# A change to a kernel

A Trainium2 kernel in raw Bass. Each change is traced through the code before it is run; then its result is given, and at the end why.

## The inputs

From the reference program:

~~~python
D_MODEL = 1024
BATCH = 1
SEQ = 256
DEPTH = 2
HG_HEADS = 4
HG_KDIM = 128
HG_VDIM = 128
HG_CHUNK = 64
ATT_GROUPS = ((128, 1), (512, 4), (2048, 16))
N_GROUPS = 3
ATT_HEADS = 4
ATT_DIM = 128
ROPE_THETA = 500000.0
ROPE_DIM = ATT_DIM // 4
D_FF = 4 * D_MODEL
EPS = 1e-6
HG_QK_W = HG_HEADS * HG_KDIM
HG_V_W = HG_HEADS * HG_VDIM
ATT_W = ATT_HEADS * ATT_DIM
ATT_QKV_W = 3 * N_GROUPS * ATT_W
SPLITS = (HG_QK_W, HG_QK_W, HG_V_W, HG_V_W, ATT_QKV_W, D_MODEL, D_MODEL)
N_IN = HG_QK_W + HG_QK_W + HG_V_W + HG_V_W + ATT_QKV_W + D_MODEL + D_MODEL
PLE_DIM = 256
HEAD_DIM = 64
DIFF_HEADS = 4
DIFF_QK = 2 * HEAD_DIM
DIFF_V = 2 * HEAD_DIM
FOX_HEADS = 4
FOX_DIM = HEAD_DIM
RET_HEADS = 4
RET_DIM = HEAD_DIM
WA = DIFF_HEADS * DIFF_V
WB = FOX_HEADS * FOX_DIM
WC = RET_HEADS * RET_DIM
MIX_WIDTH = WA + WB + WC
IN_SIZES = (DIFF_HEADS * DIFF_QK, DIFF_HEADS * DIFF_QK, WA, WB, WB, WB, FOX_HEADS, WC, WC, WC, WC)
IN_COLS = sum(IN_SIZES)
Q_BLOCK = 128
RET_CHUNK = 128
def setup_inputs(seed=0):
    out = dict(first_inputs(seed))
    for name, value in second_inputs(seed + 1).items():
        if name != "x":
            out[name + "_2"] = value
    return out
def setup_inputs(seed=0):
    import zlib
    import numpy as np
    out = dict(_drawn_inputs(seed))
    spreads = {}
    factors = {'ple_norm_2': 3.126, 'norm1_g': 3.14, 'hg_norm_g': 2.84, 'lambda_q2_2': 4.423}
    for name, (base, spread) in spreads.items():
        noise = np.random.default_rng([zlib.crc32(name.encode()), seed]).standard_normal(out[name].shape)
        drawn = base * np.exp(spread * noise) if base else spread * noise
        out[name] = __import__('jax').numpy.asarray(drawn.astype(out[name].dtype))
    for name, factor in factors.items():
        out[name] = (out[name] * factor).astype(out[name].dtype)
    return out
~~~

## The kernel

This version passes the check below. Parts that the changes do not touch are left out, as marked.

~~~python
import itertools
import numpy as np
import concourse.bass as bass
from concourse import mybir
from contextlib import ExitStack
F32 = mybir.dt.float32
F32R = mybir.dt.float32r
BF16 = mybir.dt.bfloat16
I8 = mybir.dt.int8
U32 = mybir.dt.uint32
ALU = mybir.AluOpType
ACT = mybir.ActivationFunctionType
AX = mybir.AxisListType
P = 128
T = 2
D = 1024
# ... lines 17 to 21 left out
FF2, FE, NE = 2816, 3584, 8
# ... lines 23 to 27 left out
    def at(self, *key):
        return self.sem, self.place[key]
    def inc(self, *key):
        assert self.keys[self.n] == key, (self.sem.name, self.keys[self.n], key)
        self.n += 1
        return self.sem, 1
# ... lines 34 to 38 left out
    def at(self, *key):
        return self.whole.at(self.name, *key)
    def inc(self, *key):
        return self.whole.inc(self.name, *key)
# ... lines 43 to 45 left out
    def inc(self):
        self.n += 1
        return self.sem, 1
    def now(self):
        return self.sem, self.n
class Lane:
    def __init__(self, pieces, split, late=False):
        self.pieces, self.split, self.late = pieces, split, late
        self.piece = self.cut = 0
# ... lines 55 to 68 left out
    def tick(self):
        for g in list(self.side):
            if next(g, "end") == "end":
                self.side.remove(g)
        self.rest()
# ... lines 74 to 79 left out
    def up(self, key, nk=2):
        for kp in range(nk):
            i = self.take((key, kp))
            for t in range(T):
                yield i, kp, t
                if t == 0 and self.fine:
                    self.tick()
            if kp < nk - 1:
                self.tick()
    def down(self, key, nk):
        for kp in range(nk):
            i = self.take((key, kp))
            yield i, kp
            self.tick()
    def soft(self, n, lc, beat, ready, score, turn, value):
        line, begun = [None] * (lc + 1), 0
        while begun < n or any(x is not None for x in line):
            done, turned = line[lc], line[lc - 1]
# ... lines 98 to 132 left out
def plan(dr):
# ... lines 134 to 136 left out
    def up(key, w, c0, n, K=D):
        for kp in range(K // 512):
            out.append(((key, kp), rows(w, kp, c0, n), 4, n))
    def down(key, w, r0, K):
        for kp in range(K // 256):
            out.append(((key, kp), w[r0 + kp * 256:r0 + kp * 256 + 256, :].rearrange("(k p) n -> p k n", p=P), 2, D))
    def mlp(key, gate, upw, dn, F):
        ng = -(-F // 512)
        for n in range(ng + 1):
            w = min(512, F - n * 512)
            if n < ng:
                if gate is not None:
                    up((key, "g", n), gate, n * 512, w)
                up((key, "u", n), upw, n * 512, w)
            if n:
                down((key, "d", n - 1), dn, (n - 1) * 512, min(512, F - (n - 1) * 512))
# ... lines 153 to 165 left out
        for kp in range(2):
# ... lines 167 to 186 left out
def program(nc, dr, cf, cb, ci, out):
    ctx = ExitStack()
    with ctx:
# ... lines 190 to 193 left out
        def sig(name, *keys):
            if len(keys) == 1 and isinstance(keys[0], list):
                return Sig(sem("s_" + name), keys[0])
            return Sig(sem("s_" + name), itertools.product(*[range(k) if isinstance(k, int) else k for k in keys]))
        PS = ctx.enter_context(nc.psum_tensor("PS", [P, 8, 512], F32))
# ... lines 199 to 201 left out
        XTH = sb("XTH", [P, 8, 256], F32R)
        XTL = sb("XTL", [P, 8, 256], F32R)
        HTH = sb("HTH", [P, 4, 256], F32R)
        HTL = sb("HTL", [P, 4, 256], F32R)
        RTH = sb("RTH", [P, 8, 8], F32R)
        RTL = sb("RTL", [P, 8, 8], F32R)
        X = sb("X", [P, T, D])
        XN = sb("XN", [P, T, D])
        AR = sb("AR", [P, 16384])
# ... lines 211 to 217 left out
        sm = sb("sm", [P, 256])
# ... lines 219 to 256 left out
        HM = ar(15360, 1024).rearrange("p (t n) -> p t n", t=2)
# ... lines 258 to 282 left out
        SGT = ar(2560, 2048).rearrange("p (t n) -> p t n", t=2)
# ... lines 284 to 302 left out
        G2 = ar(7168, 256).rearrange("p (t j) -> p t j", t=2)
        PC2 = ar(7424, 256).rearrange("p (t j) -> p t j", t=2)
        PT2 = ar(7680, 256)
        LB, OMB, lt = sm[:, 0:4], sm[:, 4:8], sm[:, 8:32]
# ... lines 307 to 312 stand in the diff
        for l in range(2):
            for key, ap, n in ((("n1", l), dr["norm1_g"], 8), (("n2", l), dr["norm2_g"], 8), (("nm", l), dr["norm_mix_2"], 8),
                               (("nf", l), dr["norm_ffn_2"], 8), (("pn", l), dr["ple_norm_2"], 8),
                               (("hb", l), dr["hg_lower_bounds"], 4), (("hn", l), dr["hg_norm_g"], 4),
                               (("sub", l), dr["diff_subln_2"], 1), (("rg", l), dr["ret_gn_2"], 2)):
                if key != ("n1", 0):
# ... lines 319 to 323 left out
        def gc(key, c=0, n=1):
            return G[:, rows[key][0] + c:rows[key][0] + c + n]
        PIECES = plan(dr)
        NP = len(PIECES)
        first, final = {}, {}
        for i, ((key, kp), _, _, _) in enumerate(PIECES):
# ... lines 330 to 337 left out
        wl = sig("wl", NP, 2)
        wdone = sig("wdone", NP)
        tops = {("m1", 0), ("m1", 1), ("m2", 0)}
        tdone = sig("tdone", [(i,) for key, i in sorted(final.items(), key=lambda x: x[1])
                              if key[0] != "moe" and (key[0] not in tops or key[1] != "d" or key[2] == (5 if key[0][0] == "m2" else 7))])
        def acc(key, t):
            return wdone.at(final[key]) if t else tdone.at(final[key])
# ... lines 345 to 360 left out
        rsd = sig("rsd", roots)
        mean = sig("mean", states[0] + states[1] + [("two", 1)] + tails[0] + tails[1])
        rs0 = sig("rs0", 1)
        xadd = sig("xadd", [(s, l, j, t) for s, l in (("o1", 0), ("m1", 0), ("o1", 1), ("m1", 1), ("o2", 0), ("m2", 0), ("pg", 0),
# ... lines 365 to 378 left out
        tasks = [(1, l, i) for l in range(2) for i in range(8)] + [(2, l, i) for l in range(2) for i in range(12)]
        att = [sig(x, tasks) for x in ("scored", "masked", "maxed", "exped", "turned", "copied", "valued")]
        (sc1, smk1, mx1, ex1, tr1a, pa1, pv1), (sc2, smk2, mx2, ex2, tr2, pa2, pv2) = ([x.part(b) for x in att] for b in (1, 2))
        tr1b, pd1 = (sig(x, [(l, i) for l in range(2) for i in range(4, 8)]) for x in ("tr1b", "pd1"))
# ... lines 383 to 391 stand in the diff
        e2 = sig("e2", 2, ("vf", "qkb", "qa", "ka", "va", "qkc", "vgc"), 2)
        H2X = ("qb", "kb", "qa", "ka", "qkc")
        hx2, q2h, q2v, rot2 = sig("hx2", 2, H2X, 2), sig("q2h", 2, H2X), sig("q2v", 2, H2X[:-1]), sig("rot2", 2, 2)
        rcp2, dp2 = sig("rcp2", 2, 12), sig("dp2", 2, range(4, 12))
# ... lines 396 to 431 left out
        def sync():
# ... lines 433 to 439 left out
            for cut in range(NP + 1):
# ... lines 441 to 443 left out
                if cut == moe_end + 1:
                    yield
                    i = 0
                    for e in range(NE):
                        for n in range(FE // 512):
                            cs = slice(n * 512, n * 512 + 512)
# ... lines 450 to 591 left out
        def tensor():
# ... lines 593 to 595 left out
            turned = [None] * 4
            def bank(b):
                if free[b] is not None:
                    pe.wait_ge(*free[b])
                    free[b] = None
# ... lines 601 to 604 left out
            def pair(o, lh, ll, c, a, b, k, start, stop, second=None, fresh=None):
                fresh = turned[c] if fresh is None else fresh
# ... lines 607 to 618 left out
                pe.wait_ge(*fresh[1])
# ... lines 620 to 630 left out
            def piece(i):
                _, _, nb, n = PIECES[i]
                return [f[:, i % WR, 0:nb * n].rearrange("p (k n) -> p k n", k=nb) for f in (WH, WL)]
            def blocks(w, c=slice(None)):
                return [w[:, k, c] for k in range(w.shape[1])]
            def group(key, n, nk=2, k0=0, banks=(4, 5)):
                for i, kp, t in lane.up(key, nk):
                    a, b = piece(i)
                    if t == 0:
                        pe.wait_ge(*wl.at(i, 0))
                    if kp == 0:
                        bank(banks[t])
                    for k in (0, 2):
                        if t == 0 and k == 2:
                            pe.wait_ge(*wl.at(i, 1))
                        m = pair(PS[:, banks[t], 0:n], *xt(t), (k0 + kp * 4 + k) // 2, blocks(a), blocks(b), k,
                                 kp == 0 and k == 0, kp == nk - 1 and k == 2)
                    if t == 1:
                        m.then_inc(*wdone.inc(i))
# ... lines 650 to 655 stand in the diff
                    pe.wait_ge(*wl.at(i, 0))
                    for j in range(2):
                        for t in range(T):
                            if begin and kp == 0:
                                bank(b0 + 2 * t + j)
                            js, ts = slice(j * 512, j * 512 + 512), slice(t * P, t * P + P)
                            m = pair(PS[:, b0 + 2 * t + j, :], lambda c: lh[:, c, ts], lambda c: ll[:, c, ts], kp, blocks(a, js),
                                     blocks(b, js), 0, begin and kp == 0, end and kp == nk - 1,
                                     wl.at(i, 1) if (j, t) == (0, 0) else None, fresh[kp] if fresh and (j, t) == (0, 0) else ())
                            if (j, t) == (1, 1):
                                m.then_inc(*wdone.inc(i))
                            elif (j, t) == (0, 1) and end and kp == nk - 1:
                                m.then_inc(*tdone.inc(i))
                            yield kp, j, t
            def half(key, src, h, ready, s0=None, nch=4, b0=6):
                s0 = 4 * h if s0 is None else s0
                for r in range(nch // 2):
                    if ready[r] is not None:
                        pe.wait_ge(*ready[r])
                    bank(b0 + r)
                    for c in range(2):
                        for t in range(T):
                            cc = s0 + 2 * r + c
                            m = pe.transpose(PS[:, b0 + r, c * 256 + t * P:c * 256 + t * P + P], src[:, t, cc * P:cc * P + P], ident)
                    m.then_inc(*tx.inc(*key, h, r))
                    free[b0 + r] = xl.at(*key, h, r)
                    if key[0] != "pt":
                        turned[2 * h + r] = xh.at(*key, h, r), xl.at(*key, h, r)
# ... lines 684 to 792 left out
            def mlp_turn(s, l, n):
                pe.wait_ge(*mu.at(s, l, n, 1))
                for r in range(1 if (s, n) == ("m2", 5) else 2):
                    bank(6 + r)
                    for c in range(2):
                        for t in range(T):
                            m = pe.transpose(PS[:, 6 + r, c * 256 + t * P:c * 256 + t * P + P],
                                             HM[:, t, (2 * r + c) * P:(2 * r + c) * P + P], ident)
# ... lines 801 to 830 stand in the diff
            pe.wait_ge(ld_i, 16)
            pe.wait_ge(ld_g0, 16)
            pe.transpose(PS[:, 7, 0:8], G0, ident[0:8, 0:8]).then_inc(*gt.inc(0))
            free[7] = gcol.at(0)
            half(("n1", 0), X, 0, ((ld_x, 16), None))
            for l in range(2):
# ... lines 837 to 868 left out
                for n in range(2):
                    for kp, t in group(("out1", l, n), 512):
                        if (n, kp, t) == (0, 0, 0):
                            half(("ny", l), XN, 1, (yy.at(l, 1, 1), None))
                        if (n, kp, t) == (1, 0, 1):
                            half(("n2", l), X, 0, (xadd.at("o1", l, 0, 1), None))
# ... lines 875 to 884 stand in the diff
                if dst_rot:
                    yield
                pe.wait_ge(*(rot2.at(l, 1) if dst_rot else e2.at(l, name, 1)))
                for b in range(2):
                    bank(6 + b)
# ... lines 890 to 921 left out
            def attend2(l):
# ... lines 923 to 926 left out
                def score(i):
                    kind, t, pr = place(i)
                    nk = (t + 1) * P
# ... lines 930 to 955 left out
                def value(i):
                    kind, t, pr = place(i)
# ... lines 958 to 1028 left out
            def experts():
# ... lines 1030 to 1171 left out
                down = [lane.take((("moe", "d", NE - 1, FE // 512 - 1), kp)) for kp in range(2)]
# ... lines 1173 to 1195 left out
            def fallback():
# ... lines 1197 to 1201 left out
                for e in range(NE):
# ... lines 1203 to 1217 left out
                    for n in range(FE // 512):
# ... lines 1219 to 1237 left out
                        for kp in range(2):
                            pe.wait_ge(ld_o[i % 2], 16 * (i // 2 + 1))
                            wb = WB[:, i % 2, :].rearrange("p (k n) -> p k n", k=2)
                            for j in range(2):
                                for k in range(2):
                                    m = pe.matmul(PS[:, 2 + j, :], HT2[:, 2 * kp + k, :], wb[:, k, j * 512:j * 512 + 512],
                                                  start=n == 0 and kp + k == 0, stop=n == FE // 512 - 1 and kp + k == 2,
                                                  skip_group_check=True)
# ... lines 1246 to 1255 left out
            for l in range(2):
# ... lines 1257 to 1300 left out
                for n in range(2):
# ... lines 1302 to 1304 left out
                    pe.wait_ge(*wl.at(i, 0))
                    for t in range(T):
                        bank(bk + t)
                        for k in (0, 2):
                            if (t, k) == (0, 2):
                                pe.wait_ge(*wl.at(i, 1))
# ... lines 1311 to 1313 left out
                    m.then_inc(*wdone.inc(i))
# ... lines 1315 to 1319 left out
                for n in range(2):
# ... lines 1321 to 1323 left out
                    pe.wait_ge(*wl.at(i, 0))
                    for t in range(T):
                        for k in (0, 2):
                            if (t, k) == (0, 2):
                                pe.wait_ge(*wl.at(i, 1))
                            m = pair(PS[:, bk + t, :], *xt(t), 2 + k // 2, blocks(a), blocks(b), k, False, k == 2)
                        if t == 0:
                            m.then_inc(*tdone.inc(i))
                        else:
                            m.then_inc(*wdone.inc(i))
                        if (n, t) == (1, 0):
                            half(("nf", l), X, 0, (xadd.at("o2", l, 0, 1), None))
# ... lines 1336 to 1342 stand in the diff
                half(("pn", 0), X, 0, (xadd.at("m2", 0, 0, 1), None))
                pe.wait_ge(*xl.at("pt", 0, 0, 0))
                for kp, j, t in group_down(("pp", 0), 1, PTH, PTL, True, True):
                    pass
                for n in range(2):
                    for kp, t in group(("pg", 0, n), 512):
# ... lines 1349 to 1360 left out
            for t in range(T):
                bank(t)
                for kp, i in enumerate(last):
                    a, b = piece(i)
                    if t == 0:
                        pe.wait_ge(*wl.at(i, 0))
                    for k in range(4):
                        kk = kp * 4 + k
                        if (t, k) == (0, 2):
                            pe.wait_ge(*wl.at(i, 1))
                        m = mm3(PS[:, t, :], XTH[:, kk, t * P:t * P + P], XTL[:, kk, t * P:t * P + P], a[:, k, :], b[:, k, :],
                                kk == 0, kk == 7)
                    if t:
                        m.then_inc(*wdone.inc(i))
                    elif kp:
                        m.then_inc(*tdone.inc(i))
        def scalar():
# ... lines 1378 to 1389 left out
            def half(key, h, gains, hi=XTH, nch=4, b0=6):
                for r in range(nch // 2):
                    d0, pv = 4 * h + 2 * r, PS[:, b0 + r, :].rearrange("p (c m) -> p c m", c=2)
                    act.wait_ge(*tx.at(*key, h, r))
                    if gains[2 * r] is None:
                        act.copy(hi[:, d0:d0 + 2, :], pv).then_inc(*xh.inc(*key, h, r))
                    else:
                        act.activation(hi[:, d0, :], pv[:, 0, :], ACT.Copy, scale=gains[2 * r])
                        act.activation(hi[:, d0 + 1, :], pv[:, 1, :], ACT.Copy, scale=gains[2 * r + 1]).then_inc(*xh.inc(*key, h, r))
            def gain4(key, h):
                return [gc(key, 4 * h + c) for c in range(4)]
            def norm(key, x0, x1):
                for t, x in enumerate((x0, x1)):
                    if x is not None:
                        act.wait_ge(*x)
                    m = act.activation(XN[:, t, :], X[:, t, :], ACT.Square, scale=D ** -0.5, accum_out=ss[:, t:t + 1])
                m.then_inc(*ssq.inc(*key))
# ... lines 1407 to 1437 left out
            def hgrn(l):
# ... lines 1439 to 1442 left out
                for t in range(T):
# ... lines 1444 to 1446 left out
                    act.activation(SG[:, 0:512], PS[:, 2 + t, :], ACT.Square, scale=P ** -0.5).then_inc(*hsq.inc(l, t))
                    yield
                lane.flags.add(("hgrn", l))
            def plain(l, g, o, fn):
                for t in range(T):
                    act.wait_ge(*acc(("in1", l, g), t))
                    act.activation(o[t], PS[:, 4 + t, :], fn, scale=rs[:, t:t + 1]).then_inc(*ev1.inc(l, g, t))
            def attend1(l):
                def score(i):
                    b, t, h, nk = i % 2, i // 4, i % 4, 3 * P * (i // 4 + 1)
                    act.wait_ge(*mx1.at(l, i))
                    act.activation(SC[:, b, 0:nk], SC[:, b, 0:nk], ACT.Exp, scale=-1.0, bias=sm[:, 48 + 4 * b:49 + 4 * b],
                                   accum_out=sm[:, 64 + 4 * t + h:65 + 4 * t + h]).then_inc(*ex1.inc(l, i))
                def turn(i):
                    n = 512 if i >= 4 else 384
                    act.wait_ge(*tr1a.at(l, i))
                    act.copy(PT[:, i % 2, 0:n], PS[:, 6, 0:n]).then_inc(*pa1.inc(l, i))
                return lane.soft(8, 1, True, lambda i: True, score, turn, lambda i: None)
            def mlp_turn(s, l, n):
# ... lines 1466 to 1500 stand in the diff
            def second_params():
                for _ in range(8):
                    yield
                act.wait_ge(*lama.at(0))
# ... lines 1505 to 1507 left out
                act.copy(RTH[:, :, :], RT[:, :].rearrange("p (c e) -> p c e", c=8)).then_inc(*rth.inc(0))
            for l in range(2):
                for g in range(17):
# ... lines 1511 to 1531 left out
                    else:
                        cs = slice((g - 13) % 2 * 512, (g - 13) % 2 * 512 + 512)
# ... lines 1534 to 1558 left out
                for n in range(2):
                    for i, kp, t in lane.up(("out1", l, n)):
                        if (n, kp, t) == (0, 0, 0):
                            half(("ny", l), 1, [None] * 4)
                        if (n, kp, t) == (1, 0, 1):
# ... lines 1564 to 1573 stand in the diff
                    act.wait_ge(*xadd.at("m1", 1, 1, 1))
                    act.activation(NJ[2 * t], X[:, t, :], ACT.Square, scale=D ** -0.5, accum_out=ss[:, t:t + 1])
                    m = act.activation(NJ[2 * t + 1], XN[:, t, :], ACT.Square, scale=D ** -0.5, accum_out=q2[:, t:t + 1])
                m.then_inc(*n2q.inc(0))
            def qk_task(l, name, to, rot=False):
                for t in range(T):
                    act.wait_ge(*acc(("in2", l, name), t))
                    act.mul(ZT2[:, t, :], PS[:, (2 if name == "qa" else 4) + t, :], rs[:, t:t + 1]).then_inc(*e2.inc(l, name, t))
# ... lines 1582 to 1592 left out
            def fox_gate(l):
                for t in range(T):
                    act.wait_ge(*acc(("in2", l, "vf"), t))
                    if t == 0:
                        act.wait_ge(*(rsd.at("nm", 1) if l else rs0.at(0)))
                    act.mul(VB[:, t, :], PS[:, 4 + t, 0:256], rs[:, t:t + 1]).then_inc(*e2.inc(l, "vf", t))
# ... lines 1599 to 1604 left out
            def qkb_task(l):
                for t in range(T):
                    act.wait_ge(*acc(("in2", l, "qkb"), t))
# ... lines 1608 to 1652 left out
            def retention(l):
# ... lines 1654 to 1657 left out
                act.activation(q3, MIX[:, :, 768:1024].rearrange("p t (h d) -> p t h d", h=4), ACT.Square,
                               scale=0.125).then_inc(*rsq.inc(l))
# ... lines 1660 to 1753 left out
            for l in range(2):
# ... lines 1755 to 1803 left out
                    half(("pt", 1), 0, [None] * 2, PTH, 2, b0=0)
                for n in range(2):
                    lane.take((("out2", l, n), 1))
                    if n == 1:
# ... lines 1808 to 1814 stand in the diff
                half(("pn", 0), 0, gain4(("pn", 0), 0))
                for _ in lane.down(("pp", 0), 1):
                    pass
                for n in range(2):
                    for i, kp, t in lane.up(("pg", 0, n)):
# ... lines 1820 to 1824 left out
                    for t in range(T):
                        act.wait_ge(*acc(("pg", 0, n), t))
                        if (n, t) == (0, 0):
                            act.wait_ge(*rsd.at("pn", 0))
                        act.activation(SGT[:, t, n * 512:n * 512 + 512], PS[:, 4 + t, :], ACT.Sigmoid,
                                       scale=rs[:, t:t + 1]).then_inc(*pgs.inc(0, n, t))
            def gate(n, t):
                act.wait_ge(*acc(("pg", 1, n), t))
                if (n, t) == (0, 0):
                    act.wait_ge(*rsd.at("pn", 1))
                act.activation(SGT[:, t, n * 512:n * 512 + 512], PS[:, (6, 0)[n] + t, :], ACT.Sigmoid,
                               scale=rs[:, t:t + 1]).then_inc(*pgs.inc(1, n, t))
            def squares(n, t):
                cs = slice(n * 512, n * 512 + 512)
                act.wait_ge(*xadd.at("pg", 1, n, t))
# ... lines 1840 to 1861 left out
        def vector():
# ... lines 1863 to 1871 left out
            def half(key, h, gains, hi=XTH, lo=XTL, nch=4, b0=6):
                for r in range(nch // 2):
                    d0, pv = 4 * h + 2 * r, PS[:, b0 + r, :].rearrange("p (c m) -> p c m", c=2)
                    dve.wait_ge(*xh.at(*key, h, r))
                    if gains[2 * r] is None:
                        m = dve.tensor_tensor(lo[:, d0:d0 + 2, :], pv, hi[:, d0:d0 + 2, :].bitcast(F32), ALU.subtract)
                    else:
                        for c in range(2):
                            m = dve.scalar_tensor_tensor(out=lo[:, d0 + c, :], in0=pv[:, c, :], scalar=gains[2 * r + c],
                                                         in1=hi[:, d0 + c, :].bitcast(F32), op0=ALU.mult, op1=ALU.subtract)
                    m.then_inc(*xl.inc(*key, h, r))
            def gain4(key, h):
                return [gc(key, 4 * h + c) for c in range(4)]
# ... lines 1885 to 1991 left out
            def attend1(l):
                def score(i):
# ... lines 1994 to 2007 left out
                    dve.tensor_reduce(mx, s2, AX.X, ALU.min).then_inc(*mx1.inc(l, i))
# ... lines 2009 to 2012 left out
                def value(i):
                    t, h = i // 4, i % 4
                    if h == 3:
# ... lines 2016 to 2018 left out
                        dve.wait_ge(*own.now())
# ... lines 2020 to 2024 left out
            def mlp_turn(s, l, n):
                for r in range(1 if (s, n) == ("m2", 5) else 2):
                    dve.wait_ge(*mth.at(s, l, n, r))
                    dve.tensor_tensor(HTL[:, 2 * r:2 * r + 2, :], PS[:, 6 + r, :].rearrange("p (c m) -> p c m", c=2),
                                      HTH[:, 2 * r:2 * r + 2, :].bitcast(F32), ALU.subtract).then_inc(*mtl.inc(s, l, n, r))
            def add_x(s, l, dkey, j):
                for t in range(T):
# ... lines 2032 to 2056 stand in the diff
                        lane.tick()
                    else:
                        mlp_turn(s, l, n - 1)
                    if n:
                        nk = min(512, F - (n - 1) * 512) // 256
# ... lines 2062 to 2069 stand in the diff
            half(("n1", 0), 0, gain4(("n1", 0), 0))
            def second_params():
                for _ in range(8):
                    yield
                dve.wait_ge(ld_m, N_LDM)
                for l in range(2):
                    for j in range(2):
                        dve.tensor_tensor(LQ[:, l, 2 * j, :], LQ[:, l, 2 * j, :], LQ[:, l, 2 * j + 1, :], ALU.mult).then_inc(*own.inc())
                        dve.wait_ge(*own.now())
# ... lines 2079 to 2087 left out
                dve.tensor_tensor(RTL[:, :, :], RT[:, :].rearrange("p (c e) -> p c e", c=8), RTH[:, :, :].bitcast(F32),
                                  ALU.subtract).then_inc(*rtl.inc(0))
            def times_gain(j):
                js = slice(j * 512, j * 512 + 512)
                for t in range(T):
                    if t == 0:
                        dve.wait_ge(*xadd.at("m1", 1, j, 1))
                    m = dve.tensor_tensor(XN[:, t, js], X[:, t, js], GB1[:, js], ALU.mult)
                m.then_inc(*tg.inc(j))
            def first_of_two():
# ... lines 2098 to 2113 left out
            for l in range(2):
# ... lines 2115 to 2141 left out
                for n in range(2):
                    for t in range(T):
# ... lines 2144 to 2146 left out
                        dve.wait_ge(*acc(("bra", l, n), t))
                        dve.tensor_tensor(o, PS[:, (4, 0)[n] + t, :], o, ALU.mult).then_inc(*bra.inc(l, n, t))
                for n in range(2):
                    for _ in lane.up(("brb", l, n), 1):
                        pass
                    for t in range(T):
# ... lines 2153 to 2155 left out
                        dve.wait_ge(*acc(("brb", l, n), t))
                        dve.tensor_tensor(z, PS[:, (2, 4)[n] + t, :], z, ALU.mult).then_inc(*own.inc())
                        dve.wait_ge(*own.now())
                        dve.tensor_tensor(o, o, z, ALU.add).then_inc(*yy.inc(l, n, t))
                half(("ny", l), 0, [None] * 4)
                for n in range(2):
                    for i, kp, t in lane.up(("out1", l, n)):
                        if (n, kp, t) == (0, 0, 0):
                            half(("ny", l), 1, [None] * 4)
                        if (n, kp, t) == (1, 0, 1):
                            half(("n2", l), 0, gain4(("n2", l), 0))
                    for t in range(T):
                        xo = X[:, t, n * 512:n * 512 + 512]
                        dve.wait_ge(*acc(("out1", l, n), t))
# ... lines 2170 to 2179 stand in the diff
                if rot:
                    yield
                else:
                    dve.wait_ge(*hx2.at(l, name, 1))
# ... lines 2184 to 2186 left out
            def fox_gate(l):
# ... lines 2188 to 2196 left out
                dve.wait_ge(*own.now())
# ... lines 2198 to 2200 left out
                dve.wait_ge(*own.now())
# ... lines 2202 to 2205 left out
                dve.tensor_tensor(y, x, z, ALU.subtract).then_inc(*lf.inc(l))
# ... lines 2207 to 2234 left out
            def attend2(l):
# ... lines 2236 to 2239 left out
                def score(i):
                    kind, t, _ = place(i)
                    b, nk = i % 4, (t + 1) * P
# ... lines 2243 to 2257 left out
                def turn(i):
                    kind, _, _ = place(i)
# ... lines 2260 to 2268 left out
                def value(i):
                    kind, t, pr = place(i)
# ... lines 2271 to 2332 left out
            def experts():
# ... lines 2334 to 2339 left out
                mx, f8, oh, o1 = (te(sm[:, o:o + 16]) for o in (152, 168, 184, 228))
# ... lines 2341 to 2482 left out
                for j in range(2):
                    for t in range(T):
                        xo = X[:, t, j * 512:j * 512 + 512]
# ... lines 2486 to 2490 left out
            def fallback():
                dve.wait_ge(*wl.at(moe_end - 1, 1))
                for e in range(NE):
# ... lines 2494 to 2510 left out
                    for t in range(T):
                        for j in range(2):
                            xo = X[:, t, j * 512:j * 512 + 512]
# ... lines 2514 to 2516 left out
            for l in range(2):
# ... lines 2518 to 2562 left out
                for n in range(2):
                    lane.take((("out2", l, n), 1))
                    for t in range(T):
                        if (n, t) == (1, 0):
                            half(("nf", l), 0, gain4(("nf", l), 0))
                        xo = X[:, t, n * 512:n * 512 + 512]
                        dve.wait_ge(*acc(("out2", l, n), t))
# ... lines 2570 to 2576 stand in the diff
                half(("pn", 0), 0, gain4(("pn", 0), 0))
                for _ in lane.down(("pp", 0), 1):
                    pass
                for n in range(2):
                    for i, kp, t in lane.up(("pg", 0, n)):
# ... lines 2582 to 2585 left out
                    for t in range(T):
                        sg, xo = SGT[:, t, n * 512:n * 512 + 512], X[:, t, n * 512:n * 512 + 512]
                        if t == 0:
                            dve.wait_ge(*acc(("pp", 0), n))
# ... lines 2590 to 2592 left out
                        dve.tensor_tensor(xo, xo, sg, ALU.add).then_inc(*xadd.inc("pg", 0, n, t))
            def add_gated(n, t):
                cs = slice(n * 512, n * 512 + 512)
                sg, xo = SGT[:, t, cs], X[:, t, cs]
# ... lines 2597 to 2601 left out
                dve.tensor_tensor(xo, xo, sg, ALU.add).then_inc(*xadd.inc("pg", 1, n, t))
                if (n, t) == (0, 0):
                    dve.wait_ge(ld_f2, 16)
                dve.wait_ge(*xadd.at("pg", 1, n, t))
# ... lines 2606 to 2679 left out
def kernel(**inputs):
# ... lines 2681 to 2688 left out
    cs = []
    for name, a in zip(("cf", "cb", "ci"), constants()):
        arrays[f"const_{name}"] = a
        cs.append(nc.dram_tensor(f"const_{name}", a.shape, mybir.dt.from_np(a.dtype), kind="ExternalInput").ap())
# ... lines 2693 to 2696 left out
~~~

## The check

Each version is built for the chip and then run in the instruction-level simulator with its race detector on. The run must end, and the outputs must be finite and agree with the reference within bounds. A version can fail by a data race, a semaphore race, a deadlock, NaN or inf, wrong values, a read of memory that it has not written, or a refusal by the build. The simulator fills memory that was never written with NaN and refuses most reads of bytes that still belong to an earlier tile.

## Change 1, to the kernel above

~~~diff
--- before.py
+++ after.py
@@ -307,6 +307,7 @@
         ss, rs, r4 = sm[:, 32:34], sm[:, 34:36], sm[:, 40:44]
         NLAM, lp, LF = sm[:, 80:82], sm[:, 84:88], sm[:, 88:136]
         r8 = sm[:, 200:208].rearrange("p (t h) -> p t h", t=2)
+        rr = sm[:, 250:252]
         q2, r2, r1 = sm[:, 208:210], sm[:, 210:212], sm[:, 212:214]
         s4 = sm[:, 216:220].rearrange("p (t n) -> p t n", t=2)
         rows, gains_in = {}, []
@@ -383,9 +384,9 @@
         oad = sig("oad", 2, 2)
         zsa, zsb, bra, yy = sig("zsa", 2), sig("zsb", 2), sig("bra", 2, 2, 2), sig("yy", 2, 2, 2)
         MLP = [("m1", 0, n) for n in range(8)] + [("m1", 1, n) for n in range(8)] + [("m2", 0, n) for n in range(6)]
+        MLPR = [k + (r,) for k in MLP for r in range(1 if k == ("m2", 0, 5) else 2)]
         mr, mu = sig("mr", [k + (t,) for k in MLP for t in range(T)]), sig("mu", [k + (t,) for k in MLP for t in range(T)])
-        MLPR = [k + (r,) for k in MLP for r in range(1 if k == ("m2", 0, 5) else 2)]
-        mt, mth, mtl = sig("mt", MLPR), sig("mth", MLPR), sig("mtl", MLPR)
+        mt, mth, mtl = sig("mt", [k for k in MLPR if k[0] == "m2"]), sig("mth", MLPR), sig("mtl", MLPR)
         tg, n2q = sig("tg", 2), sig("n2q", 1)
         par_a, par_v = sig("par_a", [("lame", 0), ("rth", 0)]), sig("par_v", [("lama", 0), ("lamd", 0), ("rtl", 0)])
         (lame, rth), (lama, lamd, rtl) = (par_a.part(x) for x in ("lame", "rth")), (par_v.part(x) for x in ("lama", "lamd", "rtl"))
@@ -650,6 +651,42 @@
                     elif kp == nk - 1:
                         m.then_inc(*tdone.inc(i))
                     yield kp, t
+            def group_turned(key):
+                for i, kp, t in lane.up(key):
+                    a, b = (blocks(w) for w in piece(i))
+                    o = [PS[:, 4 + t, s * 256:s * 256 + 256] for s in range(2)]
+                    cs = [slice((2 * t + s) * P, (2 * t + s) * P + P) for s in range(2)]
+                    if t == 0:
+                        pe.wait_ge(*wl.at(i, 0))
+                    if kp == 0:
+                        bank(4 + t)
+                    for k in (0, 2):
+                        if t == 0 and k == 2:
+                            pe.wait_ge(*wl.at(i, 1))
+                        c, start, stop = (kp * 4 + k) // 2, kp == 0 and k == 0, kp == 1 and k == 2
+                        fresh = turned[c]
+                        if fresh is not None:
+                            pe.wait_ge(*fresh[0])
+                        for s in range(2):
+                            for d in range(2):
+                                h = XTH[:, 2 * c + d, :]
+                                pe.matmul(o[s], a[k + d][:, cs[s]], h, start=start and s + d == 0, stop=False, skip_group_check=True)
+                                if fresh is None:
+                                    m = pe.matmul(o[s], a[k + d][:, cs[s]], XTL[:, 2 * c + d, :], start=False, stop=False,
+                                                  skip_group_check=True)
+                                m = pe.matmul(o[s], b[k + d][:, cs[s]], h, start=False, stop=stop and d == 1, skip_group_check=True)
+                        if fresh is not None:
+                            pe.wait_ge(*fresh[1])
+                            turned[c] = None
+                            for s in range(2):
+                                for d in range(2):
+                                    m = pe.matmul(o[s], a[k + d][:, cs[s]], XTL[:, 2 * c + d, :], start=False, stop=stop and d == 1,
+                                                  skip_group_check=True)
+                    if t == 1:
+                        m.then_inc(*wdone.inc(i))
+                    elif kp == 1:
+                        m.then_inc(*tdone.inc(i))
+                    yield kp, t
             def group_down(key, nk, lh, ll, begin, end, b0=0, fresh=None):
                 for i, kp in lane.down(key, nk):
                     a, b = piece(i)
@@ -801,30 +838,45 @@
                     m.then_inc(*mt.inc(s, l, n, r))
                     free[6 + r] = mtl.at(s, l, n, r)
                 return [(mth.at(s, l, n, r), mtl.at(s, l, n, r)) for r in range(1 if (s, n) == ("m2", 5) else 2)]
-            def mlp(s, l, F, norm, start):
+            def mlp1(l, start):
+                s, ng = "m1", 8
+                key = (s, l)
+                for n in range(ng + 1):
+                    if n < ng:
+                        for kp, t in group_turned((key, "u", n)):
+                            if (n, kp, t) == (0, 0, 0):
+                                half(("n2", l), X, 1, (xadd.at("o1", l, 1, 1), None))
+                        free[4], free[5] = (mu.at(s, l, n, t) for t in range(T))
+                        lane.tick()
+                    if n:
+                        ht = [(mth.at(s, l, n - 1, r), mtl.at(s, l, n - 1, r)) for r in range(2)]
+                        for kp, j, t in group_down((key, "d", n - 1), 2, HTH, HTL, n == 1, n == ng, 0, ht):
+                            if n == ng and (kp, j, t) == (1, 1, 0):
+                                start()
+                for t in range(T):
+                    for j in range(2):
+                        free[2 * t + j] = xadd.at(s, l, j, t)
+            def mlp(s, l, F, norm):
                 key, ng = (s, l), -(-F // 512)
                 for n in range(ng + 1):
                     if n < ng:
-                        kind = "u" if s == "m1" else "g"
-                        for kp, t in group((key, kind, n), min(512, F - n * 512)):
+                        for kp, t in group((key, "g", n), min(512, F - n * 512)):
                             if (n, kp, t) == (0, 0, 0):
                                 half(norm, X, 1, (xadd.at("o" + s[1], l, 1, 1), None))
                             if n and (kp, t) == (0, 1):
                                 ht = mlp_turn(s, l, n - 1)
-                        free[4], free[5] = ((mu if s == "m1" else mr).at(s, l, n, t) for t in range(T))
-                        if s == "m2":
-                            lane.tick()
-                            for kp, t in group((key, "u", n), min(512, F - n * 512)):
-                                pass
-                            free[4], free[5] = (mu.at(s, l, n, t) for t in range(T))
+                        free[4], free[5] = (mr.at(s, l, n, t) for t in range(T))
+                        lane.tick()
+                        for kp, t in group((key, "u", n), min(512, F - n * 512)):
+                            pass
+                        free[4], free[5] = (mu.at(s, l, n, t) for t in range(T))
                         lane.tick()
                     else:
                         ht = mlp_turn(s, l, n - 1)
                     if n:
                         nk = min(512, F - (n - 1) * 512) // 256
                         for kp, j, t in group_down((key, "d", n - 1), nk, HTH, HTL, n == 1, n == ng, 0, ht):
-                            if n == ng and (kp, j, t) == (nk - 1, 1, 0) and start is not None:
-                                start()
+                            pass
                 for t in range(T):
                     for j in range(2):
                         free[2 * t + j] = xadd.at(s, l, j, t)
@@ -875,10 +927,10 @@
                     free[4], free[5] = xadd.at("o1", l, n, 0), xadd.at("o1", l, n, 1)
                     lane.tick()
                 if l == 0:
-                    mlp("m1", l, 4096, ("n2", l), lambda: half(("n1", 1), X, 0, (xadd.at("m1", 0, 0, 1), None)))
+                    mlp1(l, lambda: half(("n1", 1), X, 0, (xadd.at("m1", 0, 0, 1), None)))
                 else:
                     lane.side.append(iter(range(9)))
-                    mlp("m1", l, 4096, ("n2", l), lambda: half(("nm", 0), XN, 0, (tg.at(0), None)))
+                    mlp1(l, lambda: half(("nm", 0), XN, 0, (tg.at(0), None)))
             def qk_task(l, name, dst_rot):
                 yield
                 yield
@@ -1336,7 +1388,7 @@
                         free[bk + t] = xadd.at("o2", l, n, t)
                 if l == 0:
                     lane.side.append(ple_turn())
-                    mlp("m2", 0, FF2, ("nf", 0), None)
+                    mlp("m2", 0, FF2, ("nf", 0))
                 else:
                     yield from experts()
                     continue
@@ -1466,35 +1518,61 @@
                 for r in range(1 if (s, n) == ("m2", 5) else 2):
                     act.wait_ge(*mt.at(s, l, n, r))
                     act.copy(HTH[:, 2 * r:2 * r + 2, :], PS[:, 6 + r, :].rearrange("p (c m) -> p c m", c=2)).then_inc(*mth.inc(s, l, n, r))
-            def mlp(s, l, F, nkey, start):
+            def high(l, n, r):
+                if n:
+                    act.wait_ge(*wdone.at(first[(("m1", l), "d", n - 1)] + r))
+                act.wait_ge(*mu.at("m1", l, n, r))
+                act.copy(HTH[:, 2 * r:2 * r + 2, :], HM[:, r, :].rearrange("p (c m) -> p c m", c=2)).then_inc(*mth.inc("m1", l, n, r))
+            def mlp1(l, start):
+                nkey, key, ng = ("n2", l), ("m1", l), 8
+                for n in range(ng + 1):
+                    if n < ng:
+                        for i, kp, t in lane.up((key, "u", n)):
+                            if (n, kp, t) == (0, 0, 0):
+                                half(nkey, 1, gain4(nkey, 1))
+                                norm(nkey, xadd.at("o1", l, 1, 1), None)
+                            if n and (kp, t) == (0, 0):
+                                if n == 1:
+                                    high(l, 0, 0)
+                                high(l, n - 1, 1)
+                        for t in range(T):
+                            act.wait_ge(*acc((key, "u", n), t))
+                            act.activation(HM[:, t, :], PS[:, 4 + t, :], ACT.Relu).then_inc(*mr.inc("m1", l, n, t))
+                        lane.tick()
+                    if n:
+                        for i, kp in lane.down((key, "d", n - 1), 2):
+                            if n < ng and kp == 1:
+                                high(l, n, 0)
+                            if n == ng and kp == 0:
+                                high(l, n - 1, 1)
+                            if n == ng and kp == 1:
+                                start()
+            def mlp(s, l, F, nkey):
                 key, ng = (s, l), -(-F // 512)
                 for n in range(ng + 1):
                     w = min(512, F - n * 512)
                     if n < ng:
-                        kind, fn = ("u", ACT.Relu) if s == "m1" else ("g", ACT.Silu)
-                        for i, kp, t in lane.up((key, kind, n)):
+                        for i, kp, t in lane.up((key, "g", n)):
                             if (n, kp, t) == (0, 0, 0):
                                 half(nkey, 1, gain4(nkey, 1))
                                 norm(nkey, xadd.at("o" + s[1], l, 1, 1), None)
                             if n and (kp, t) == (0, 1):
                                 mlp_turn(s, l, n - 1)
                         for t in range(T):
-                            act.wait_ge(*acc((key, kind, n), t))
+                            act.wait_ge(*acc((key, "g", n), t))
                             if (n, t) == (0, 0):
                                 act.wait_ge(*rsd.at(*nkey))
-                            act.activation(HM[:, t, 0:w], PS[:, 4 + t, 0:w], fn, scale=rs[:, t:t + 1]).then_inc(*mr.inc(s, l, n, t))
-                        if s == "m2":
-                            lane.tick()
-                            for i, kp, t in lane.up((key, "u", n)):
-                                pass
+                            act.activation(HM[:, t, 0:w], PS[:, 4 + t, 0:w], ACT.Silu, scale=rs[:, t:t + 1]).then_inc(*mr.inc(s, l, n, t))
+                        lane.tick()
+                        for i, kp, t in lane.up((key, "u", n)):
+                            pass
                         lane.tick()
                     else:
                         mlp_turn(s, l, n - 1)
                     if n:
                         nk = min(512, F - (n - 1) * 512) // 256
                         for i, kp in lane.down((key, "d", n - 1), nk):
-                            if n == ng and kp == nk - 1 and start is not None:
-                                start()
+                            pass
             act.dma_start(G0, dr["norm1_g"][0].rearrange("(c p) -> c p", p=P)).then_inc(ld_g0, 16)
             act.wait_ge(*gcol.at(0))
             half(("n1", 0), 0, gain4(("n1", 0), 0))
@@ -1564,10 +1642,10 @@
                             half(("n2", l), 0, gain4(("n2", l), 0))
                     lane.tick()
                 if l == 0:
-                    mlp("m1", l, 4096, ("n2", l), lambda: half(("n1", 1), 0, gain4(("n1", 1), 0)))
+                    mlp1(l, lambda: half(("n1", 1), 0, gain4(("n1", 1), 0)))
                 else:
                     lane.side.append(second_params())
-                    mlp("m1", l, 4096, ("n2", l), lambda: half(("nm", 0), 0, gain4(("nm", 0), 0)))
+                    mlp1(l, lambda: half(("nm", 0), 0, gain4(("nm", 0), 0)))
             def two_norms():
                 half(("nm", 0), 1, gain4(("nm", 0), 1))
                 for t in range(T):
@@ -1808,7 +1886,7 @@
                         half(("nf", l), 0, gain4(("nf", l), 0))
                 if l == 0:
                     lane.side.append(ple_turn())
-                    mlp("m2", 0, FF2, ("nf", 0), None)
+                    mlp("m2", 0, FF2, ("nf", 0))
                 else:
                     yield from experts()
                     continue
@@ -2032,25 +2110,61 @@
                     xo = X[:, t, j * 512:j * 512 + 512]
                     if t == 0:
                         dve.wait_ge(*acc(dkey, j))
-                    dve.tensor_tensor(xo, PS[:, 2 * t + j, :], xo, ALU.add).then_inc(*xadd.inc(s, l, j, t))
-            def mlp(s, l, F, nkey, start):
+                    if s == "m1":
+                        dve.scalar_tensor_tensor(out=xo, in0=PS[:, 2 * t + j, :], scalar=rr[:, t:t + 1], in1=xo, op0=ALU.mult,
+                                                 op1=ALU.add).then_inc(*xadd.inc(s, l, j, t))
+                    else:
+                        dve.tensor_tensor(xo, PS[:, 2 * t + j, :], xo, ALU.add).then_inc(*xadd.inc(s, l, j, t))
+            def low(l, n, r):
+                dve.wait_ge(*mth.at("m1", l, n, r))
+                dve.tensor_tensor(HTL[:, 2 * r:2 * r + 2, :], HM[:, r, :].rearrange("p (c m) -> p c m", c=2),
+                                  HTH[:, 2 * r:2 * r + 2, :].bitcast(F32), ALU.subtract).then_inc(*mtl.inc("m1", l, n, r))
+            def mlp1(l, start):
+                nkey, key, ng = ("n2", l), ("m1", l), 8
+                for n in range(ng + 1):
+                    if n < ng:
+                        for i, kp, t in lane.up((key, "u", n)):
+                            if (n, kp, t) == (0, 0, 0):
+                                half(nkey, 1, gain4(nkey, 1))
+                            if n and (kp, t) == (0, 0):
+                                if n == 1:
+                                    low(l, 0, 0)
+                                low(l, n - 1, 1)
+                        for t in range(T):
+                            dve.wait_ge(*mr.at("m1", l, n, t))
+                            dve.tensor_tensor(HM[:, t, :], PS[:, 4 + t, :], HM[:, t, :], ALU.mult).then_inc(*mu.inc("m1", l, n, t))
+                        if n == 1:
+                            dve.wait_ge(*rsd.at(*nkey))
+                            dve.tensor_tensor(rr, rs, rs, ALU.mult).then_inc(*own.inc())
+                            squared = own.now()
+                        lane.tick()
+                    if n:
+                        for i, kp in lane.down((key, "d", n - 1), 2):
+                            if n < ng and kp == 1:
+                                low(l, n, 0)
+                            if n == ng and kp == 0:
+                                low(l, n - 1, 1)
+                            if n == ng and kp == 1:
+                                dve.wait_ge(*squared)
+                                add_x("m1", l, (key, "d", n - 1), 0)
+                                start()
+                add_x("m1", l, (key, "d", ng - 1), 1)
+            def mlp(s, l, F, nkey):
                 key, ng = (s, l), -(-F // 512)
                 for n in range(ng + 1):
                     w = min(512, F - n * 512)
                     if n < ng:
-                        for i, kp, t in lane.up((key, "u" if s == "m1" else "g", n)):
+                        for i, kp, t in lane.up((key, "g", n)):
                             if (n, kp, t) == (0, 0, 0):
                                 half(nkey, 1, gain4(nkey, 1))
                             if n and (kp, t) == (0, 1):
                                 mlp_turn(s, l, n - 1)
-                        if s == "m2":
-                            lane.tick()
-                            for i, kp, t in lane.up((key, "u", n)):
-                                pass
+                        lane.tick()
+                        for i, kp, t in lane.up((key, "u", n)):
+                            pass
                         for t in range(T):
                             hm_ = HM[:, t, 0:w]
-                            if s == "m2":
-                                dve.wait_ge(*acc((key, "u", n), t))
+                            dve.wait_ge(*acc((key, "u", n), t))
                             dve.wait_ge(*mr.at(s, l, n, t))
                             dve.scalar_tensor_tensor(out=hm_, in0=PS[:, 4 + t, 0:w], scalar=rs[:, t:t + 1], in1=hm_, op0=ALU.mult,
                                                      op1=ALU.mult).then_inc(*mu.inc(s, l, n, t))
@@ -2062,8 +2176,6 @@
                         for i, kp in lane.down((key, "d", n - 1), nk):
                             if n == ng and kp == nk - 1:
                                 add_x(s, l, (key, "d", n - 1), 0)
-                                if start is not None:
-                                    start()
                 add_x(s, l, (key, "d", ng - 1), 1)
             dve.wait_ge(*gt.at(0))
             dve.tensor_copy(G[:, NG:NG + 8], PS[:, 7, 0:8]).then_inc(*gcol.inc(0))
@@ -2170,10 +2282,10 @@
                         dve.tensor_tensor(xo, PS[:, 4 + t, :], xo, ALU.add).then_inc(*xadd.inc("o1", l, n, t))
                     lane.tick()
                 if l == 0:
-                    mlp("m1", l, 4096, ("n2", l), lambda: half(("n1", 1), 0, gain4(("n1", 1), 0)))
+                    mlp1(l, lambda: half(("n1", 1), 0, gain4(("n1", 1), 0)))
                 else:
                     lane.side.append(second_params())
-                    mlp("m1", l, 4096, ("n2", l), first_of_two)
+                    mlp1(l, first_of_two)
             def qk_task(l, name, to, rot=False):
                 yield
                 yield
@@ -2570,7 +2682,7 @@
                         dve.tensor_tensor(xo, PS[:, (4, 2)[n] + t, :], xo, ALU.add).then_inc(*xadd.inc("o2", l, n, t))
                 if l == 0:
                     lane.side.append(ple_turn())
-                    mlp("m2", 0, FF2, ("nf", 0), None)
+                    mlp("m2", 0, FF2, ("nf", 0))
                 else:
                     yield from experts()
                     continue
~~~

### Trace

1. The hunks in order.
- `rr = sm[:, 250:252]`: two columns.
- `MLPR` moves up. `mt` keeps only m2 keys, while `mth` and `mtl` keep all.
- PE `group_turned`: banks 4 and 5, weights stationary, XTH/XTL moving.
- PE `mlp1` drops the m1 transposes through banks 6 and 7. `mlp` becomes m2 only. The callers follow.
- ACT `high`: HM to HTH, waits `wdone` and `mu`. `mlp1` applies Relu unscaled. The m2 `mlp` and the callers follow.
- DVE `add_x` scales by `rr`. `low`: HM minus HTH to HTL. `mlp1` multiplies unscaled and forms `rr`. The m2 `mlp` and the callers follow.

2. Arithmetic. The old hidden value was relu(rs·u)·(rs·u), which equals rs²·relu(u)·u because rs is positive. The new one holds relu(u)·u, and the factor returns in `scalar=rr[:, t:t + 1]` with rr = rs·rs. The down output has tokens on partitions, bank `2 * t + j`, so column t of rr fits its rows. All eight n accumulate before the one scaling, which is linear.

3. Layout. `o[s]` is bank 4+t, columns 256s to 256s+255, with weight columns (2t+s)·128. For t=1, s=1 that is columns 384 to 511. HM[:, r] viewed as `(c m)` with c=2 is therefore hidden chunks 2r and 2r+1 over 256 tokens. HTH[:, 2r:2r+2, :] expects exactly that, and down piece kp reads pair kp.

4. PSUM flags. Two groups share each bank. Does the second erase the first? `start=start and s + d == 0` is true once per bank, at kp=0, k=0. The Trainium skill's PSUM page says that first matmul clears the whole bank's bits; the s=1 half then overwrites on its first write and adds afterwards, on disjoint columns. XTL is added later when fresh, still without start. A stop on the `b` product before the late XTL products has no effect on the data, and `skip_group_check=True` is given. Each output is 256 fp32 columns, within a bank.

5. Products. With fresh None: high·high, weight-high·XTL and weight-low·high are issued. With fresh set, the XTL pass follows `pe.wait_ge(*fresh[1])`. Neither path omits or doubles a term. At kp=0, c is 0 and 1; at kp=1 it is 2 and 3, whose `turned` entries `half(("n2", l), X, 1, ...)` filled after (0,0,0).

6. Completion counts. Each up piece increments `wdone` at t=1 and, at kp=1, `tdone` at t=0: the same keys and order as `group`. `mth` and `mtl` run (0,0),(0,1) in up 1; (1,0) in down 0, kp=1; (1,1) in up 2; and so on to (7,0) in down 6 and (7,1) in the n=8 down at kp=0. That is `MLPR` order, sixteen per layer. `mt` is incremented only in `mlp_turn`, now m2 only.

7. HTH reuse. Does `high(l, n, 0)` overwrite a pair PE still reads? It waits `wdone.at(first[d, n - 1] + 0)`, the piece that reads pair 0 of n-1; r=1 waits the next piece. `low` waits `mth`, so HTL inherits both. For n=0 in l=1, ACT already waited on xadd m1, which follows down 7 of l=0.

8. Deadlock, middle trip n=3. PE runs up 3, then down 2. Down 2 kp 0 needs HT(2,0), made in down 1 kp 1; down 2 kp 1 needs HT(2,1), made in up 3 at (0,0). HT(3,0) waits for down 2 piece 0, whose operands all exist. Last trip: HT(7,1) waits down 6 piece 1, then PE's down 7 kp 1 can go. Nothing points forward. First trip: HT(0,·) waits only `mu`.

9. Banks 4 and 5. PE's `bank(4 + t)` waits `mu(n-1, t)`, and `mu` waits `mr`, so both readers are done. DVE dropped no `acc` wait: m1 never had its own, and ACT's `acc` precedes `mr`. Banks 6 and 7 keep `free` from xl of n2, so `start()` still waits correctly.

10. rr. The ACT wait on rsd at (0,0) is gone; who now guards rs? Nothing in m1 reads rs except DVE at n==1, after `dve.wait_ge(*rsd.at(*nkey))`. The result is read at n=8 after `dve.wait_ge(*squared)`. The next norm overwrites ss only after xadd m1, behind these on DVE. Printed sm users end at 243; the left-out ones cannot be checked. The scaled add has one PSUM tensor input and an SBUF scalar, which is legal.

11. HM reuse, the delicate one. ACT's Relu for n+1 writes HM[:, t], which ACT's own `high(n, t)` reads before. DVE's `low(n, t)` reads the same bytes. What makes ACT wait for it? Its printed wait is only `acc((key, "u", n + 1), t)`, a PE count. PE's up n+1 waits `mu(n, t)`, which DVE posts before `low`, and `wl` for both pieces. If DVE makes the low weight halves, `lane.up` takes piece kp=1 of up n+1 after (0,0), where `low(l, n, 1)` stands, and `low(l, n, 0)` is earlier still. Then `wl` carries the order through PE to ACT. That holds if `wl` is DVE's and is not run ahead beyond that piece. The producer of `wl` and the look-ahead of `rest` are in lines left out, so this stays open.

12. Ticks. Each engine's m1 path still has the lane.up ticks, one after the up and one per down piece, so the side tasks stay aligned across PE, ACT and DVE.

13. Weighing. Algebra, layout, flags, key order, HTH reuse and progress all close. The riskiest new access is the read of HM in `low` against the next Relu. It is closed only through the `pe.wait_ge(*wl.at(i, 1))` of up n+1, if DVE supplies that count after `low`. The calls sit at (0, 0), ahead of the second piece, which fits such an ordering. The forecast is a pass, with a data race on HM as the main alternative.

Verdict before the run: it passes the check (chance of passing: 64 in 100).

### Result

The version failed with a data race.

~~~text
RaceCondition: Single-core race (core 0)
WRITE(AR) without proper synchronization with prior op READ(AR) which is DVE instruction #273, but this WRITE is only synchronized with DVE instructions through #270.
Prior Instruction I-11892 : DVE TensorTensor wait:S[s_mth]>=1 out=[dt.float32r@HTL_set:[[1024, 128], [1, 512]]] in=[dt.float32@AR_set+15360:[[16384, 128], [1, 512]], dt.float32@HTH_set:[[1024, 128], [1, 512]]] op=AluOpType.subtract  update:S[s_mtl]++1
Current Instruction I-9902 : ACT Activation wait:S[s_tdone]>=25 out=[dt.float32@AR_set+15360:[[16384, 128], [1, 512]]] in=[dt.float32@PS_set+2048:[[4096, 128], [1, 512]], 0, 1, 0] func=ActivationFunctionType.Relu  update:S[s_mr]++1
~~~

## Trying a fix

Step 11 named this race and left it open: DVE #273 is `low(0, 0, 0)` reading HM[:, 0] (AR+15360), while ACT's Relu for n=1, t=0 waits only `s_tdone>=25`. DVE is covered through #270 only. That Relu needs `mtl` of (n-1, t), which `low` posts.

~~~diff
--- before.py
+++ after.py
@@ -1538,4 +1538,6 @@
                         for t in range(T):
                             act.wait_ge(*acc((key, "u", n), t))
+                            if n:
+                                act.wait_ge(*mtl.at("m1", l, n - 1, t))
                             act.activation(HM[:, t, :], PS[:, 4 + t, :], ACT.Relu).then_inc(*mr.inc("m1", l, n, t))
                         lane.tick()
~~~

The count of `mtl` for (n-1, t) comes after the DVE read of HM[:, t], so each later Relu is ordered behind it. Both `low` calls of n-1 precede the multiply of n on DVE and need only ACT's earlier `high`, so no cycle appears. No count changes. For n=0 of layer 1 the `xadd` chain already orders it. The main risk is a fault hidden so far, for instance another user of sm columns 250 to 251. Chance of passing: 83 in 100.

The patched version passed the check.

The run confirms that the added wait on `mtl` closes the race, though the patched version was not run on a chip. It cures the fault: `mtl` of (n-1, t) marks the end of the very read that Relu n would overwrite. PE could instead wait for `mtl` of (n-1, 0) before the product of up n that posts `tdone`, and for `mtl` of (n-1, 1) before the product that posts its last `wdone`.

## Why change 1 failed

The next writer of a row must be ordered behind the completion of its last reader, and a count from another engine proves that only if the reader's completion leads to it. In the code, DVE posts `mu` before `low` starts, and PE waits for `mtl` of n-1 only in down n-1, after up n.

The earlier kernel's `mlp_turn` formed `HTL` from PSUM, and HM was read by PE transposes. The transposes stood before kp=1 of the same group, which posts the `tdone` and `wdone` that the two Relu calls await.

The overview page of the Trainium skill calls unsynchronised access a real hazard. A late `low` on a chip would subtract from new values and corrupt `HTL`; not run.

The trace in hindsight. Step 11 asked the right question and left it open: `pe.wait_ge(*wl.at(i, 1))` would order the Relu only if DVE posts that count after `low`. Step 13 kept this condition, yet forecast a pass on it. The message shows that the condition did not hold: PE makes that wait before the product that posts `tdone`, and the Relu is still ordered behind DVE only through #270, while `low` is #273. A weight count guards a weight slot, and weights may be prepared ahead of use: the kernel indexes them through a ring, `f[:, i % WR, ...]`. No printed line ties `wl` to `low`. In the failing version the only printed m1 waiter for `mtl` is PE's `group_down`, through `ht`. Step 8 had the order at hand: PE runs up 3 before down 2, so PE meets `mtl(2, ...)` after the `tdone` and `wdone` counts that release Relu 3. Step 7 checked reuse of HTH with care, but HM, now read by two engines instead of PE's transposes, needed the same proof.

To carry over. When a change adds a read of a buffer or moves it to another engine, find the wait, direct or through other engines' counts, that orders the next writer behind that read's completion. A count on another engine's work, or a weight-ready count that may run ahead, proves it only if that count itself follows the completion.
